# A change to a kernel

A Trainium2 kernel in raw Bass. Each change is traced through the code before it is run; then its result is given, and at the end why.

## The inputs

From the reference program:

~~~python
D_MODEL = 1024
BATCH = 1
SEQ = 1024
DEPTH = 1
CTX_LEN = 256
GRID_W = 64
DN_HEADS = 4
DN_DK = 128
DN_DV = 128
SSM_HEADS = 8
SSM_P = 64
SSM_N = 128
SSM_G = 2
CHUNK = 64
CONV_K = 3
N_EXPERTS = 16
EC_CAPACITY_FACTOR = 2
D_EXPERT = 512
EPS = 1e-6
DN_QK = DN_HEADS * DN_DK
DN_VW = DN_HEADS * DN_DV
SSM_DI = SSM_HEADS * SSM_P
SSM_BC = SSM_G * SSM_N
D_MIX = DN_VW + SSM_DI
CONV_SPLITS = (DN_QK, DN_QK, DN_VW, SSM_DI, SSM_BC, SSM_BC)
CONV_CH = sum(CONV_SPLITS)
REST_SPLITS = (DN_VW, SSM_DI, 2 * DN_HEADS, 2 * DN_HEADS, 2 * SSM_HEADS)
D_IN_PROJ = CONV_CH + sum(REST_SPLITS)
kernel_name = "hybrid_dit_deltanet_ssd_ecmoe"
_drawn_inputs = setup_inputs
def setup_inputs(seed: int = 0) -> dict:
    key = jax.random.key(seed)
    ks = jax.random.split(key, 24)
    f32 = jnp.float32
    def nrm(k, shape, scale):
        return jax.random.normal(k, shape, f32) * scale
    def a_log(k, shape):
        return jnp.log(jax.random.uniform(k, shape, f32, 1.0, 16.0))
    def dt_bias(k, shape):
        dt = jnp.exp(jax.random.uniform(k, shape, f32, float(np.log(1e-3)), float(np.log(1e-1))))
        return dt + jnp.log(-jnp.expm1(-dt))
    return {
        "x": nrm(ks[0], (BATCH, SEQ, D_MODEL), 1.0),
        "c": nrm(ks[1], (BATCH, D_MODEL), 1.0),
        "ctx": nrm(ks[2], (BATCH, CTX_LEN, D_MODEL), 1.0),
        "c_ctx": nrm(ks[3], (D_MODEL,), 1.0),
        "ada_w": nrm(ks[4], (DEPTH, D_MODEL, 6 * D_MODEL), 0.3 * D_MODEL ** -0.5),
        "ada_b": nrm(ks[5], (DEPTH, 6 * D_MODEL), 0.02),
        "norm_g": 1.0 + nrm(ks[6], (DEPTH, 4, D_MODEL), 0.1),
        "w_in": nrm(ks[7], (DEPTH, D_MODEL, D_IN_PROJ), D_MODEL ** -0.5),
        "conv_w": nrm(ks[8], (DEPTH, CONV_CH, CONV_K, CONV_K), 1.0 / CONV_K),
        "conv_b": nrm(ks[9], (DEPTH, CONV_CH), 0.02),
        "dn_A_log": a_log(ks[10], (DEPTH, 2, DN_HEADS)),
        "dn_dt_bias": dt_bias(ks[11], (DEPTH, 2, DN_HEADS)),
        "dn_norm_g": 1.0 + nrm(ks[12], (DEPTH, DN_DV), 0.1),
        "ssm_A_log": a_log(ks[13], (DEPTH, 2, SSM_HEADS)),
        "ssm_dt_bias": dt_bias(ks[14], (DEPTH, 2, SSM_HEADS)),
        "ssm_D": 1.0 + nrm(ks[15], (DEPTH, SSM_HEADS), 0.1),
        "ssm_norm_g": 1.0 + nrm(ks[16], (DEPTH, SSM_DI), 0.1),
        "w_out": nrm(ks[17], (DEPTH, D_MIX, D_MODEL), D_MIX ** -0.5),
        "router_w": nrm(ks[18], (DEPTH, D_MODEL, N_EXPERTS), D_MODEL ** -0.5),
        "exp_w_gate": nrm(ks[19], (DEPTH, N_EXPERTS, D_MODEL, D_EXPERT), D_MODEL ** -0.5),
        "exp_w_up": nrm(ks[20], (DEPTH, N_EXPERTS, D_MODEL, D_EXPERT), D_MODEL ** -0.5),
        "exp_w_down": nrm(ks[21], (DEPTH, N_EXPERTS, D_EXPERT, D_MODEL), D_EXPERT ** -0.5),
    }
def setup_inputs(seed=0):
    import zlib
    import numpy as np
    out = dict(_drawn_inputs(seed))
    spreads = {}
    factors = {'ctx': 31.077,
     'c_ctx': 33.638,
     'conv_b': 3.783,
     'dn_A_log': 3.173,
     'dn_norm_g': 3.249,
     'ssm_D': 30.134,
     'ssm_A_log': 3.371,
     'ssm_dt_bias': 2.968,
     'ssm_norm_g': 3.802}
    for name, (base, spread) in spreads.items():
        noise = np.random.default_rng([zlib.crc32(name.encode()), seed]).standard_normal(out[name].shape)
        drawn = base * np.exp(spread * noise) if base else spread * noise
        out[name] = jnp.asarray(drawn.astype(out[name].dtype))
    for name, factor in factors.items():
        out[name] = (out[name] * factor).astype(out[name].dtype)
    return out
~~~

## The kernel

This version passes the check below. Parts that the changes do not touch are left out, as marked.

~~~python
from contextlib import ExitStack
import concourse.bass as bass
from concourse import mybir
P = 128
F32 = mybir.dt.float32
U32 = mybir.dt.uint32
ALU = mybir.AluOpType
ACT = mybir.ActivationFunctionType
AX = mybir.AxisListType
EPS = 1e-6
NEG = -1.0e30
def hybrid_block(nc, x, c, ctx, c_ctx, ada_w, ada_b, norm_g, w_in, conv_w, conv_b, dn_A_log, dn_dt_bias,
                 dn_norm_g, ssm_A_log, ssm_dt_bias, ssm_D, ssm_norm_g, w_out, router_w,
                 exp_w_gate, exp_w_up, exp_w_down, out):
    T, D = x.shape[1:]
    TC = ctx.shape[1]
    DN_H, DK, SSM_H, SSM_P, SSM_G, GW = 4, 128, 8, 64, 2, 64
    KD = D // P
    NL, NC = T // P, TC // P
    NT = NL + NC
    TA = T + TC
# ... lines 22 to 24 left out
    GR = T // GW
    QK = DN_H * DK
    DI = SSM_H * SSM_P
    CONV_CH = conv_w.shape[1]
# ... lines 29 to 31 left out
    OFF_Z = CONV_CH
# ... lines 33 to 35 left out
    BL = 32
    NB = P // BL
    assert CAP == P and NGATE == 2 * (2 * DN_H + SSM_H) and D == 8 * P and QK == 512 and DI == 512
    def dram(name, shape):
        return nc.dram_tensor(name, shape, F32, kind="Internal").ap()
    zt_dram = dram("zt_dram", (DN_H, P, T))
    z_dram = dram("z_dram", (NL, P, DI))
    scan_dram = dram("scan_dram", (2, NL, P, QK + DI))
    h2_dram = dram("h2_dram", (T, D))
    y_dram = dram("y_dram", (T, D))
# ... lines 46 to 49 left out
    kb_dram = dram("kb_dram", (NT, DN_H, NB, BL * BL))
    qk_dram = dram("qk_dram", (NL, P, QK))
    kt_dram = dram("kt_dram", (NT, P, QK))
    xy_dram = dram("xy_dram", (2, 2, NT, DN_H, NB, BL * BL))
    with ExitStack() as es:
# ... lines 55 to 57 left out
        def sem(name):
            if name not in sems:
                sems[name] = es.enter_context(nc.semaphore(name))
            return sems[name]
        ident = sb("ident", [P, P])
        ones = sb("ones", [P, P])
# ... lines 64 to 70 left out
        silu_c = sb("silu_c", [P, KD, 2])
        mods = sb("mods", [P, 6 * KD, 2])
# ... lines 73 to 88 left out
        AREA = 49664
        arena = sb("arena", [P, AREA])
# ... lines 91 to 99 left out
        BT = take(SSM_G * TA).rearrange("p (h t) -> p h t", h=SSM_G)
        CT = take(SSM_G * T).rearrange("p (h t) -> p h t", h=SSM_G)
        VT0 = at[0]
        vtok = take(NT * QK).rearrange("p (t n) -> p t n", t=NT)
        XT0 = at[0]
# ... lines 105 to 115 left out
        CIN0 = at[0]
# ... lines 117 to 120 left out
        ctmp = take(TA)
        STG0 = at[0]
        stage = [take(QK) for _ in range(2)]
        g32, b32 = (take(2 * BL).rearrange("p (d n) -> p d n", d=2) for _ in range(2))
        g32c, b32c = take(BL), take(BL)
        zero = arena[:, 49152:49152 + 512]
        assert at[0] <= 49152
        LB = 256
# ... lines 129 to 152 stand in the diff
        ada_k = ada_w.rearrange("a (k p) n -> (a p) k n", p=P)
        w_k = w_in.rearrange("a (k p) n -> (a p) k n", p=P)
        rw_k = router_w.rearrange("a (k p) n -> (a p) k n", p=P)
        taps_k = conv_w.rearrange("a (m p) i j -> (a p) m (i j)", p=P)
        NAB = 2 * D // 512
        tiles = []
        for i in range(DN_H):
            tiles.append((OFF_K + i * P, "k", i, True))
        for i in range(SSM_G):
            tiles.append((OFF_B + i * P, "B", i, True))
        for i in range(DN_H):
            tiles.append((OFF_Q + i * P, "q", i, False))
        for i in range(SSM_G):
# ... lines 166 to 177 stand in the diff
        def n_conv(m):
# ... lines 179 to 187 stand in the diff
            return [(0, 512), (512, 512)] + ([(1024, TC)] if tiles[m][3] else [])
        jobs = [[] for _ in range(NM + 1)]
        jobs[1] += [("grow", 0, 0), ("grow", 1, 0)]
        for m in range(1, NM + 1):
            kind, i = tiles[m - 1][1:3]
# ... lines 193 to 196 left out
            elif kind == "zs":
                jobs[m] += [("ztok", m - 1, part) for part in range(2)]
        for i in range(DN_H):
            jobs[i + 3] += [("ktok", i, part) for part in range(len(XG))]
        for t in range(NT):
            jobs[M_K3 + 3 + t // 2] += [("kk", t, 0)]
        for t in range(NL):
# ... lines 204 to 211 stand in the diff
                AUX[job] = len(AUX)
        N_AUX = len(AUX)
        hflat = arena[:, W0:W0 + NT * D]
        beta_f = beta[:].rearrange("p t d h -> p t (d h)")
        def heads(ap, h=DN_H):
            return ap.rearrange("p (h n) -> p h n", h=h)
# ... lines 218 to 223 left out
        def cols(t, n=1):
            return slice(t * P, (t + n) * P)
        at[0] = W0
        L4 = DN_H * P
        E, AT, Xd, Yd, W, Y, Q, kgT, qgT, QE, ktail, R, U, S = ([] for _ in range(14))
# ... lines 229 to 277 left out
        def pe_scan(pe):
            mm = nc.tensor.matmul
# ... lines 280 to 388 left out
        def act_scan(act):
            a = nc.scalar.activation
            def decay(step):
                d, n = step
                act.wait_ge(sem("s_de"), turn(d, n + 1))
                a(flat(E[d]), flat(E[d]), ACT.Exp).then_inc(sem("s_ee"), 1)
            def decay8(step):
                d, n = step
                act.wait_ge(sem("s_d8"), turn(d, nl(step) + 1))
                a(flat(E8[d]), flat(E8[d]), ACT.Exp).then_inc(sem("s_e8"), 1)
# ... lines 399 to 414 left out
            def evac(src, dst, step, after, name):
                d, n = step
                act.wait_ge(sem(after[0]), after[1])
                a(flat(dst), src[:], ACT.Copy).then_inc(sem(name), 1)
            for s in range(-2, 2 * NS):
# ... lines 420 to 433 left out
                if lat(own):
# ... lines 435 to 438 left out
                    a(ost[d][:, 0:QK], bC[d][:], ACT.Copy).then_inc(sem("s_o"), 1)
# ... lines 440 to 444 left out
        def dve_scan(dve, link):
# ... lines 446 to 464 left out
            def block_p(step):
                d, n = step
                dve.wait_ge(sem("s_blk"), part(4, step, 2))
                v.tensor_tensor(Y[d], Yd[d], heads(bA[d][:]), ALU.subtract).then_inc(sem("s_py"), 1)
            def block_y(step):
                d, n = step
                dve.wait_ge(sem("s_blk"), part(4, step, 4))
                v.tensor_tensor(Y[d], Y[d], heads(bA[d][:]), ALU.add).then_inc(sem("s_py"), 1)
            def rest(step):
                d, n = step
                dve.wait_ge(sem("s_ks"), turn(d, n))
                v.tensor_tensor(flat(R[d]), vtok[:, tile_of(step), :], bB[d][:], ALU.subtract).then_inc(sem("s_r"), 1)
# ... lines 477 to 579 left out
                p.memset(flat(AT[d]), 0.0).then_inc(sem("zero"), 1)
                p.memset(flat(XY[d]), 0.0).then_inc(sem("zero"), 1)
# ... lines 582 to 648 left out
                    sp_.wait_ge(sem("zero"), 1 + 2 * (s + 3))
# ... lines 650 to 713 left out
        ORD = [NL // 2 - 1 - t // 2 if t % 2 == 0 else NL // 2 + t // 2 for t in range(NL)]
        def scan_over(eng):
            eng.wait_ge(sem("y_zero"), 32 * NL)
# ... lines 717 to 755 left out
                    sp_.wait_ge(sem("y_zero"), 32 * NL)
# ... lines 757 to 767 left out
        def pe_tail(pe):
            mm, tr = nc.tensor.matmul, nc.tensor.transpose
# ... lines 770 to 863 left out
        def act_tail(act):
            a = nc.scalar.activation
            scan_over(act)
            def sqrt_of(src, dst, n, name, c):
                a(dst, src, ACT.Sqrt, scale=1.0 / n, bias=eps1[:]).then_inc(sem(name), c)
# ... lines 869 to 925 left out
            a(aff, aff, ACT.Exp).then_inc(sem("lexp"), 1)
            act.wait_ge(sem("affps"), 1)
            for h in range(2):
                a(affT[:, h * 512:(h + 1) * 512], ps[2 + h][0:E_N, :], ACT.Copy).then_inc(sem("lexp"), 1)
            for e in range(E_N + 1):
# ... lines 931 to 938 left out
                if e >= 1:
                    s = (e - 1) % 2
                    act.wait_ge(sem("hidps"), e)
                    a(hidT[s], heads(ps[4][:]), ACT.Copy).then_inc(sem("hidT"), 1)
                if e < E_N:
                    s = e % 2
                    act.wait_ge(sem("gu"), e + 1)
                    a(hid[s], ps[2][:], ACT.Silu).then_inc(sem("sg"), 1)
# ... lines 947 to 952 left out
        def dve_tail(dve, link):
# ... lines 954 to 962 left out
            def front(t):
# ... lines 964 to 970 left out
                v.tensor_tensor(fb[s][:, QK:D], fb[s][:, QK:D], zb_[s], ALU.mult).then_inc(sem("merged"), 1)
# ... lines 972 to 985 left out
            def back_sum(t):
                s = t % 2
                dve.wait_ge(sem("bsq"), 5 * t + 2)
                v.tensor_tensor(sm[s][:, 2:3], sm[s][:, 0:1], sm[s][:, 1:2], ALU.add).then_inc(sem("msum"), 1)
            def back_x2(t):
# ... lines 991 to 993 left out
                for h in range(2):
                    hs_ = slice(h * 512, (h + 1) * 512)
                    ins = v.scalar_tensor_tensor(x2[:, ORD[t], hs_], ps[2 + 2 * s + h][:], sm[s][:, 2:3], rowv[:, 0, hs_],
# ... lines 997 to 999 left out
                v.tensor_tensor(x2[:, ORD[t], :], x2[:, ORD[t], :], xr[s], ALU.add).then_inc(sem("x2"), 1)
            def back_h2(t):
# ... lines 1002 to 1008 left out
                v.tensor_tensor(h2[s], h2[s], rowv[:, 2, :], ALU.add).then_inc(sem("h2"), 1)
# ... lines 1010 to 1030 left out
            v.tensor_tensor(aff, aff, bc(lmax, E_N), ALU.subtract).then_inc(sem("route"), 1)
# ... lines 1032 to 1056 left out
            for t in range(NL):
# ... lines 1058 to 1060 left out
                v.tensor_tensor(yt[:, t, :], yt[:, t, :], x2[:, t, :], ALU.add).then_inc(sem("fin"), 1)
        def pool_tail(pool):
# ... lines 1063 to 1070 left out
            pool.wait_ge(sem("y_zero"), 32 * NL)
# ... lines 1072 to 1077 left out
            for e in range(E_N):
# ... lines 1079 to 1084 left out
                p.indirect_dma_start(y_dram, bass.IndirectOffsetOnAxis(ap=idxT[:, e:e + 1], axis=0), ye[e % 2], None,
                                     compute_op=ALU.add).then_inc(sem("y_sc"), 16)
# ... lines 1087 to 1100 left out
        def staged(job):
            n = [0, 0]
            for k, j in enumerate([j for m in range(NM + 1) for j in jobs[m] if j[0] in ("kk", "qk")]):
                if j == job:
                    return k % 2, n[k % 2]
                n[k % 2] += 16 * (1 + NB) if j[0] == "kk" else 16
            return n
        N_STAGED = staged(None)
        def tile_cols(m, n):
            i = tiles[m][2]
            return slice(i * n, (i + 1) * n)
        @block.sync
        def _(sp_):
            for dst, src in small:
                sp_.dma_start(dst, src).then_inc(sem("small_in"), 16)
# ... lines 1116 to 1122 left out
            for t in range(NT):
                src = x_t[t] if t < NL else ctx_t[t - NL]
                sp_.dma_start(xall[:, t, :], src).then_inc(sem(f"tile_in{t // 2}"), 16)
            sp_.dma_start(wring[0][:, :, 0:NGATE], w_k[:, :, OFF_GATE:OFF_GATE + NGATE]).then_inc(sem("w_in0"), 16)
            def late_load(b):
                if b < 2:
                    sp_.wait_ge(sem("kst_out0"), 16 * DN_H // 2)
# ... lines 1130 to 1163 stand in the diff
                if m + 1 >= NW:
                    sp_.wait_ge(sem("w_used"), m + 1 - NW + 1)
                col = tiles[m][0]
                sp_.dma_start(wring[s], w_k[:, :, col:col + P]).then_inc(sem(f"w_in{s}"), 16)
                mj = m - 4
                for kind, i, part in (jobs[mj] if mj >= 0 else []):
                    if kind == "grow" and i == 0:
                        sp_.wait_ge(sem("aux_used"), AUX[(kind, i, part)] + 1)
# ... lines 1172 to 1175 left out
                    elif kind == "grow":
                        sp_.wait_ge(sem("aux_used"), AUX[(kind, i, part)] + 1)
                        sp_.dma_start(bd_dram.rearrange("w r p -> r w p"), bst.rearrange("r (w p) -> r w p", w=2))\
                            .then_inc(sem("g_out"), 16)
                    elif kind == "ktok" and part == len(XG) - 1:
                        sp_.wait_ge(sem("aux_used"), AUX[(kind, i, part)] + 1)
                        sp_.dma_start(kt_dram[:, :, cols(i)].rearrange("t p c -> p t c"), kst[i % 2])\
                            .then_inc(sem(f"kst_out{i % 2}"), 16)
                    elif kind == "kk":
                        sp_.wait_ge(sem("aux_used"), AUX[(kind, i, part)] + 1)
                        st = staged((kind, i, part))[0]
                        sp_.dma_start(kk_dram[i], stage[st]).then_inc(sem(f"stg_out{st}"), 16)
                        for b in range(NB):
# ... lines 1189 to 1227 stand in the diff
            s = (m + 1) % NW
            eng.wait_ge(sem(f"w_in{s}"), 16 * ((m + 1) // NW + 1))
        @block.gpsimd
        def _(pool):
            p = nc.gpsimd
            chain = [0]
            def link(ins):
                chain[0] += 1
                ins.then_inc(sem("pool_chain"), 1)
                pool.wait_ge(sem("pool_chain"), chain[0])
            p.memset(ident[:], 0.0).then_inc(sem("c1"), 1)
            p.memset(ones[:], 1.0).then_inc(sem("c1"), 1)
# ... lines 1240 to 1242 left out
            p.affine_select(out=ident[:], in_=ident[:], compare_op=ALU.not_equal, fill=1.0,
                            base=0, pattern=[[-1, P]], channel_multiplier=1).then_inc(sem("c1"), 1)
            for d, s in ((0, 1), (1, -1)):
                p.affine_select(out=neg_mask[:, d, :], in_=neg_mask[:, d, :], compare_op=ALU.is_ge,
                                fill=NEG, base=0, pattern=[[s, P]], channel_multiplier=-s)\
                    .then_inc(sem("c1"), 1)
                p.affine_select(out=cum_mask[:, d, :], in_=cum_mask[:, d, :], compare_op=ALU.is_ge,
                                fill=0.0, base=0, pattern=[[s, P]], channel_multiplier=-s)\
                    .then_inc(sem("c1"), 1)
            p.memset(zero, 0.0).then_inc(sem("zero"), 1)
            for m in range(NM):
                kind, i, has_ctx = tiles[m][1:]
                if kind in ("k", "q"):
                    n = i + 1 if kind == "k" else DN_H + i + 1
                    dst = {"k": kT, "q": qT}[kind][:, i, :]
# ... lines 1258 to 1270 stand in the diff
            link(p.affine_select(out=zc, in_=zc, compare_op=ALU.is_ge, fill=0.0, base=-1,
                                 pattern=[[-1, BL], [1, BL]], channel_multiplier=0))
# ... lines 1273 to 1287 stand in the diff
                link(p.tensor_tensor(zc[:, j + 1:BL, 0:j + 1], zc[:, j + 1:BL, 0:j + 1], tm, ALU.subtract))
            link(p.affine_select(out=zc, in_=zc, compare_op=ALU.is_ge, fill=0.0, base=0,
                                 pattern=[[1, BL], [-1, BL]], channel_multiplier=0))
# ... lines 1291 to 1298 stand in the diff
            pool.wait_ge(sem("w_used"), NM + 1)
            pool.wait_ge(sem("aux_used"), N_AUX)
            pool.wait_ge(sem("xy_out"), 64)
            pool_scan(pool)
            pool_tail(pool)
        @block.tensor
        def _(pe):
            mm, tr = nc.tensor.matmul, nc.tensor.transpose
            pe.wait_ge(sem("c1"), 5)
            pe.wait_ge(sem("small_in"), 16 * len(small))
            nc.tensor.transpose(ps[0][:, 0:NV], vrows, ident[0:NV, 0:NV]).then_inc(sem("vT"), 1)
            nc.tensor.matmul(ps[1][:, 0:56], ones[0:1, :], srow[0:1, :], start=True, stop=True)\
                .then_inc(sem("vT"), 1)
            pe.wait_ge(sem("silu_c"), 2)
# ... lines 1313 to 1347 left out
            for m in range(NM + 1):
# ... lines 1349 to 1369 left out
                for job in jobs[m]:
                    kind, i, part = job
                    aux = AUX[job]
                    if aux >= 2:
                        pe.wait_ge(sem("aux_used"), aux - 1)
                    bank = ps[6 + aux % 2]
# ... lines 1376 to 1386 left out
                    elif kind == "norm":
                        pe.wait_ge(sem("silu"), n_conv(i) + 1)
                        o, w = parts_of(i)[part]
                        last = mm(bank[:, 0:w], ones[:], ctmp[:, o:o + w], start=True, stop=True)
                    elif kind == "tok":
                        pe.wait_ge(sem("silu"), n_conv(i) + 1)
                        src = BT[:, tiles[i][2], :] if tiles[i][1] == "B" else ctmp
                        t0, nt = XG[part]
                        for q in range(nt):
                            last = tr(bank[:, cols(q)], src[:, cols(t0 + q)], ident[:])
# ... lines 1397 to 1403 stand in the diff
                        for q in range(nt):
                            last = tr(bank[:, cols(q)], kT[:, i, cols(t0 + q)], ident[:])
                    elif kind == "kk":
                        pe.wait_ge(sem("nrm_mul"), DN_H)
                        for h in range(DN_H):
                            last = mm(bank[:, cols(h)], kT[:, h, cols(i)], kT[:, h, cols(i)], start=True, stop=True)
                    elif kind == "qk":
                        pe.wait_ge(sem("nrm_mul"), 2 * DN_H)
                        for h in range(DN_H):
                            last = mm(bank[:, cols(h)], kT[:, h, cols(i)], qT[:, h, cols(i)], start=True, stop=True)
                    elif kind == "cb":
                        pe.wait_ge(sem("silu"), n_conv(M_Z0))
                        for q in range(2):
                            for g in range(SSM_G):
# ... lines 1418 to 1426 stand in the diff
            pe.wait_ge(sem("aux_used"), N_AUX)
            pe_scan(pe)
            pe_tail(pe)
        @block.scalar
        def _(act):
# ... lines 1432 to 1435 left out
            for j, v0 in enumerate((V_C, V_CC)):
                nc.scalar.activation(silu_c[:, :, j], vcols[:, v0:v0 + KD], ACT.Silu).then_inc(sem("silu_c"), 1)
# ... lines 1438 to 1459 left out
            nc.scalar.activation(beta_f, beta_f, ACT.Exp).then_inc(sem("g_act"), 1)
            nc.scalar.activation(gb[:], gb[:], ACT.Exp).then_inc(sem("g_act"), 1)
# ... lines 1462 to 1466 left out
            nc.scalar.activation(eG[:], G[:], ACT.Exp).then_inc(sem("g_act"), 1)
            nc.scalar.activation(eGt[:], gb[:], ACT.Exp).then_inc(sem("g_act"), 1)
            nc.scalar.activation(wtail[:], ga[:], ACT.Exp).then_inc(sem("g_act"), 1)
            for m in range(NM + 1):
# ... lines 1471 to 1479 stand in the diff
                    w = TA if has_ctx else T
                    act.wait_ge(sem("conv"), n_conv(mm) + 1)
# ... lines 1482 to 1488 stand in the diff
                    if kind in ("k", "q"):
                        ins.then_inc(sem("silu_kq"), 1)
# ... lines 1491 to 1496 stand in the diff
                    if ci == 0:
                        act.wait_ge(sem("pad"), 4)
                    if tiles[m][1] == "v" and tiles[m][2] == 0:
                        act.wait_ge(sem("pad"), 8)
                    if ci >= 2:
                        act.wait_ge(sem("conv"), ci - 1)
                    if tiles[m][3]:
                        a(cin_c[ci % 2][:, 1:1 + TC], ps[3 * (m % 2) + 2][:, 0:TC], ACT.Copy).then_inc(sem("cin_c"), 1)
# ... lines 1505 to 1508 left out
                elif m < NM:
                    zi = n_z(m)
                    act.wait_ge(sem("w_used"), m + 2)
                    if zi in (2, 3):
# ... lines 1513 to 1525 stand in the diff
                    bank = ps[6 + aux % 2]
                    act.wait_ge(sem("aux"), aux + 1)
                    if kind == "grow" and i == 0:
                        last = a(gst, bank[0:NT * GD, :], ACT.Copy)
                    elif kind == "grow":
                        last = a(bst, bank[0:NT * 2 * DN_H, 0:2 * P], ACT.Copy)
                    elif kind == "norm":
                        isk = tiles[i][1] == "k"
                        o, w = parts_of(i)[part]
                        last = a(ctmp[:, o:o + w], bank[:, 0:w], ACT.Sqrt, scale=1.0 if isk else float(DK),
                                 bias=(eps1 if isk else eps_q)[:])
                    elif kind == "tok":
# ... lines 1538 to 1552 stand in the diff
                            act.wait_ge(sem(f"kst_out{i % 2}"), 16 * (i // 2))
                        last = a(kst[i % 2][:, t0:t0 + nt, :], bank[:, 0:nt * P].rearrange("p (t c) -> p t c", c=P), ACT.Copy)
                    elif kind in ("kk", "qk"):
                        st, out_ = staged(job)
                        if out_:
                            act.wait_ge(sem(f"stg_out{st}"), out_)
                        last = a(stage[st], bank[:], ACT.Copy)
                    elif kind == "cb":
# ... lines 1561 to 1568 stand in the diff
        def _(dve):
            chain = [0]
            def link(ins):
                chain[0] += 1
                ins.then_inc(sem("dve_chain"), 1)
                dve.wait_ge(sem("dve_chain"), chain[0])
# ... lines 1575 to 1590 left out
            v.scalar_tensor_tensor(gain1[:], mods[:, KD:2 * KD, :], 1.0,
                                   vcols[:, V_NG:V_NG + KD].unsqueeze(2).to_broadcast([P, KD, 2]),
                                   ALU.add, ALU.mult).then_inc(sem("vcols"), 1)
# ... lines 1594 to 1604 left out
            for d in range(2):
                a0, t0 = 2 * DN_H + d * DN_H, 4 * DN_H + d * SSM_H
                for g0, n, c0 in ((0, DN_H, a0), (DN_H, SSM_H, t0)):
                    ins = v.tensor_tensor(ga[:, :, d, g0:g0 + n], gates[:, :, c0:c0 + n],
# ... lines 1609 to 1619 left out
            v.tensor_scalar(Gf, gbf, 1.0, None, ALU.add).then_inc(sem("g_dve"), 1)
# ... lines 1621 to 1629 left out
            v.scalar_tensor_tensor(ga[:].rearrange("p t d g -> p t (d g)"), sp[:].rearrange("p t d g -> p t (d g)"),
                                   -1.0, gneg[:].rearrange("p d g -> p (d g)").unsqueeze(1)
                                   .to_broadcast([P, NT, 2 * GD]), ALU.mult, ALU.mult).then_inc(sem("g_dve"), 1)
# ... lines 1633 to 1636 left out
            v.tensor_tensor(gaf, gbf, Gf, ALU.subtract).then_inc(sem("g_dve"), 1)
# ... lines 1638 to 1641 left out
            for d in range(2):
                for w, src in enumerate((beta[:, :, d, :], G[:, :, d, 0:DN_H])):
                    v.tensor_copy(bd2[:, w, d], src).then_inc(sem("g_dve"), 1)
            dve.wait_ge(sem("taps_in"), 32)
            def conv(m):
                col, kind, i, has_ctx = tiles[m]
                ci = n_conv(m)
                tp = taps[:, col // P, :]
                acc = cacc[ci % 2]
                accg = acc[:, 0:T].rearrange("p (r c) -> p r c", c=GW)
# ... lines 1652 to 1658 stand in the diff
                    for j in (1, 2):
                        link(v.scalar_tensor_tensor(acc[:, T:TA], cin_c[ci % 2][:, j:j + TC], tp[:, 3 + j:4 + j],
                                                    acc[:, T:TA], ALU.mult, ALU.add))
                dve.wait_ge(sem("pfree"), m + 1)
                link(v.tensor_scalar(accg, cin_l[ci % 2][:, 0:GR, 0:GW], tp[:, 0:1], None, ALU.mult))
                for j in range(1, 9):
                    ins = v.scalar_tensor_tensor(accg, cin_l[ci % 2][:, j // 3:j // 3 + GR, j % 3:j % 3 + GW],
                                                 tp[:, j:j + 1], accg, ALU.mult, ALU.add)
                    if j < 8:
                        link(ins)
                    if j == 4 and m >= 1 and tiles[m - 1][1] in ("k", "q"):
                        w = TA if tiles[m - 1][3] else T
                        dve.wait_ge(sem("aux_used"), AUX[("norm", m - 1, len(parts_of(m - 1)) - 1)] + 1)
                        v.reciprocal(ctmp[:, 0:w], ctmp[:, 0:w]).then_inc(sem("nrm_rec"), 1)
# ... lines 1673 to 1720 stand in the diff
            dve_tail(dve, link)
def kernel(**inputs):
    import concourse.bacc as bacc
    import numpy as np
# ... lines 1725 to 1736 left out
~~~

## The check

Each version is built for the chip and then run in the instruction-level simulator with its race detector on. The run must end, and the outputs must be finite and agree with the reference within bounds. A version can fail by a data race, a semaphore race, a deadlock, NaN or inf, wrong values, a read of memory that it has not written, or a refusal by the build. The simulator fills memory that was never written with NaN and refuses most reads of bytes that still belong to an earlier tile. The race detector takes semaphore waits and drains, with what follows from them, as order. Queue order serves between TensorE's matmuls and transposes, except in the row-tile case below; on another engine it does not order a compute instruction's write after an earlier compute instruction's read, whatever the distance. It also counts as data races, when nothing orders them, two engines on one PSUM bank and 32-partition quadrant, reads included; two matmuls from different row tiles of one tiling mode into one bank and quadrant; and two Pool instructions in which different Q7 cores both read or both write the same 16 partitions, the cores being counted from each operand's start partition. A wait on an engine's compute instruction covers its earlier compute instructions. Most reads of SBUF or PSUM bytes last written under another tensor's name are refused, padding included.

## Change 1, to the kernel above

~~~diff
--- before.py
+++ after.py
@@ -129,24 +129,24 @@
         NLB = 4 * D // LB
         lring = [arena[:, XT0 + i * KD * LB:XT0 + (i + 1) * KD * LB].rearrange("p (k n) -> p k n", k=KD)
                  for i in range(2)]
-        lsum = arena[:, VT0:VT0 + NLB * LB].rearrange("p (b n) -> p b n", b=NLB)
+        lsum = [arena[:, o:o + LB] for o in [CIN0 + i * LB for i in range(4)] + [VT0 + i * LB for i in range(NLB - 4)]]
         gst = arena[0:NT * GD, VT0 + 4096:VT0 + 4096 + 512]
         bst = arena[0:NT * 2 * DN_H, VT0 + 4096 + 512:VT0 + 4096 + 768]
         bd2 = arena[:, VT0 + 4096 + 768:VT0 + 4096 + 928].rearrange("p (w d t h) -> p w d t h", w=2, d=2, h=DN_H)
         kst = [arena[:, XT0 + i * NT * P:XT0 + (i + 1) * NT * P].rearrange("p (t n) -> p t n", t=NT) for i in range(2)]
         def square(ap):
             return ap.rearrange("p (j i) -> p j i", i=BL)
-        z_f = arena[:, XT0:XT0 + 2048].rearrange("p (d f) -> p d f", d=2)
-        yo_f = arena[:, XT0 + 2048:XT0 + 4096].rearrange("p (d f) -> p d f", d=2)
+        z_f = arena[:, VT0:VT0 + 2048].rearrange("p (d f) -> p d f", d=2)
+        yo_f = arena[:, VT0 + 2048:VT0 + 4096].rearrange("p (d f) -> p d f", d=2)
         tmp_f = arena[:, CIN0 + 2048:CIN0 + 2560]
         tmpc = arena[:, CIN0 + 2560:CIN0 + 2816]
-        kb_f = arena[:, CIN0:CIN0 + 1024]
-        kb1_f = arena[:, STG0:STG0 + 1024]
+        kb_f = arena[:, XT0 + 2560:XT0 + 3584]
+        x1_f = arena[:, STG0:STG0 + 1024]
         zc_f = arena[0:2 * BL, VT0 + 4096:VT0 + 5120]
         dc_f = arena[0:2 * BL, XT0 + 4096:XT0 + 5120]
         kbc_f = arena[0:2 * BL, CIN0 + 1024:CIN0 + 2048]
         zbuf = [cacc[i][:, 0:T] for i in range(2)]
-        ztok = ctmp[:, 0:T].rearrange("p (t n) -> p t n", t=NL)
+        ztok = [ctmp[:, 0:T].rearrange("p (t n) -> p t n", t=NL), arena[:, 48128:48128 + T].rearrange("p (t n) -> p t n", t=NL)]
         ps = [es.enter_context(nc.psum_tensor(f"ps{i}", [P, 512], F32)) for i in range(8)]
         x_t = x.rearrange("a (t p) d -> (a t) p d", p=P)
         ctx_t = ctx.rearrange("a (t p) d -> (a t) p d", p=P)
@@ -166,12 +166,13 @@
             tiles.append((OFF_C + i * P, "C", i, False))
         for i in range(QK // P):
             tiles.append((OFF_Z + i * P, "zd", i, False))
-        for i in range(DI // P):
+        for i in range(DI // P - 1):
             tiles.append((OFF_Z + QK + i * P, "zs", i, False))
         for i in range(QK // P):
             tiles.append((OFF_V + i * P, "v", i, True))
         for i in range(DI // P):
             tiles.append((OFF_X + i * P, "x", i, True))
+        tiles.append((OFF_Z + QK + DI - P, "zs", DI // P - 1, False))
         NM = len(tiles)
         def is_conv(m):
             return tiles[m][1] not in ("zd", "zs")
@@ -179,9 +180,11 @@
             return sum(is_conv(j) for j in range(m))
         def n_z(m):
             return m - n_conv(m)
+        def z_slot(m):
+            return n_z(m) % 2 if m < NM - 1 else 0
         def n_kq(m):
             return sum(tl[1] in "kq" for tl in tiles[:m])
-        M_K3, M_Q3, M_Z0 = 3, 9, 12
+        M_K3, M_Q3, M_Z0, M_V0 = 3, 9, 12, 19
         XG = [(0, 4), (4, 4), (8, 2)]
         assert NL == 8 and NC == 2
         def parts_of(m):
@@ -204,8 +207,8 @@
             jobs[M_Q3 + 3 + t // 2] += [("qk", t, 0)]
         for t in range(NL // 2):
             jobs[M_Q3 + 4 + t] += [("cb", t, 0)]
-        for b in range(2):
-            jobs[M_Z0 + 7 + b] += [("late", b, 0)]
+        for b in range(4):
+            jobs[M_V0 + min(b, 2)] += [("late", b, 0)]
         AUX = {}
         for m in range(NM + 1):
             for job in jobs[m]:
@@ -1130,34 +1133,40 @@
                     sp_.wait_ge(sem("kst_out1"), 16 * DN_H // 2)
                 else:
                     sp_.wait_ge(sem("late"), b - 1)
+                if b == 1:
+                    sp_.wait_ge(sem("blk_dve"), 2)
                 sp_.dma_start(lring[b % 2], ada_k[:, :, NAB * 512 + b * LB:NAB * 512 + (b + 1) * LB])\
                     .then_inc(sem(f"ada_in{b % 2 + 1}"), 16)
             def batch_loads():
                 for i in range(2):
                     sp_.wait_ge(sem(f"stg_out{i}"), 16 * (1 + NB) * NT // 2)
                 sp_.wait_ge(sem("g_out"), 80)
-                sp_.wait_ge(sem("conv"), n_conv(NM) - 8)
                 bd = bd_dram.rearrange("w (d r) (b i) -> w d (r b) i", d=2, i=BL)
                 R0 = NL * DN_H * NB
+                for d in range(2):
+                    sp_.dma_start(g32[:, d], bd[1, d, 0:R0]).then_inc(sem("bin"), 16)
+                    sp_.dma_start(b32[:, d], bd[0, d, 0:R0]).then_inc(sem("bin"), 16)
+                sp_.dma_start(kb_f, kb_dram[0:NL].rearrange("t h b f -> (t h b) f")).then_inc(sem("bin"), 16)
                 for d in range(2):
                     pp = slice(BL * d, BL * (d + 1))
                     sp_.dma_start(g32c[pp], bd[1, d, R0:]).then_inc(sem("bin_c"), 16)
                     sp_.dma_start(b32c[pp], bd[0, d, R0:]).then_inc(sem("bin_c"), 16)
+            def batch_loads_ctx():
+                sp_.wait_ge(sem("conv"), n_conv(M_Z0))
+                for d in range(2):
+                    pp = slice(BL * d, BL * (d + 1))
                     sp_.dma_start(kbc_f[pp], kb_dram[NL:NT].rearrange("t h b f -> (t h b) f")).then_inc(sem("bin_c"), 16)
-                    sp_.dma_start(g32[:, d], bd[1, d, 0:R0]).then_inc(sem("bin"), 16)
-                    sp_.dma_start(b32[:, d], bd[0, d, 0:R0]).then_inc(sem("bin"), 16)
-                sp_.dma_start(kb_f, kb_dram[0:NL].rearrange("t h b f -> (t h b) f")).then_inc(sem("bin"), 16)
             def batch_out_ctx():
-                sp_.wait_ge(sem("blk_pool"), 3)
+                sp_.wait_ge(sem("blk_pool"), 2)
                 for d in range(2):
                     pp = slice(BL * d, BL * (d + 1))
                     xo = (zc_f, kbc_f)[d]
                     for x_, src in ((0, xo[pp]), (1, dc_f[pp])):
                         sp_.dma_start(xy_dram[d, x_, NL:NT].rearrange("t h b f -> (t h b) f"), src).then_inc(sem("xyc_out"), 16)
             def batch_out():
-                sp_.wait_ge(sem("blk_dve"), 3)
+                sp_.wait_ge(sem("blk_dve"), 4)
                 for d in range(2):
-                    for x_, src in ((0, z_f[:, 0] if d == 0 else kb1_f), (1, yo_f[:, d])):
+                    for x_, src in ((0, z_f[:, 0] if d == 0 else x1_f), (1, yo_f[:, d])):
                         sp_.dma_start(xy_dram[d, x_, 0:NL].rearrange("t h b f -> (t h b) f"), src).then_inc(sem("xy_out"), 16)
             for m in range(NM):
                 s = (m + 1) % NW
@@ -1189,39 +1198,27 @@
                             rows = slice(BL * b, BL * (b + 1))
                             sp_.dma_start(kb_dram[i, :, b].rearrange("h (j i) -> j h i", i=BL),
                                           heads(stage[st])[rows, :, rows]).then_inc(sem(f"stg_out{st}"), 16)
-                    elif kind == "qk":
-                        sp_.wait_ge(sem("aux_used"), AUX[(kind, i, part)] + 1)
-                        st = staged((kind, i, part))[0]
-                        sp_.dma_start(qk_dram[i], stage[st]).then_inc(sem(f"stg_out{st}"), 16)
-                    elif kind == "ztok" and part == 1:
-                        sp_.wait_ge(sem("aux_used"), AUX[(kind, i, part)] + 1)
-                        sp_.dma_start(z_dram[:, :, tile_cols(i, P)].rearrange("t p c -> p t c"), ztok)\
-                            .then_inc(sem("ztok_out"), 16)
-                if mj >= 0 and tiles[mj][1] == "zd":
-                    zi = n_z(mj)
-                    sp_.wait_ge(sem("zact"), zi + 1)
-                    sp_.dma_start(zt_dram[tiles[mj][2]], zbuf[zi % 2]).then_inc(sem(f"zb_out{zi % 2}"), 16)
-                if m == M_K3 + 9:
+                if m == M_K3 + 11:
+                    batch_loads()
+                if m == M_K3 + 12:
                     late_load(0)
+                    batch_loads_ctx()
+                if m == M_Z0 + 6:
                     late_load(1)
-                if m == M_K3 + 12:
-                    batch_loads()
+                if m == M_Z0 + 9:
+                    batch_out()
+                    late_load(2)
+                    late_load(3)
                 if m == M_Z0 + 10:
                     batch_out_ctx()
-                if m == M_Z0 + 12:
-                    batch_out()
-                if M_Z0 + 3 <= m < M_Z0 + 7:
-                    for b in range(4 * (m - M_Z0 - 3) + 2, min(4 * (m - M_Z0 - 3) + 6, NLB)):
+                if M_Z0 + 10 <= m < M_Z0 + 13:
+                    for b in range(4 * (m - M_Z0 - 9), 4 * (m - M_Z0 - 8)):
                         late_load(b)
-            y_zero_t = y_dram.rearrange("(t p) d -> t p d", p=P)
-            sp_.wait_ge(sem("zero"), 1)
-            for t in range(NL):
-                for h in range(2):
-                    sp_.dma_start(y_zero_t[t, :, h * 512:(h + 1) * 512], zero).then_inc(sem("y_zero"), 16)
             sp_.wait_ge(sem("w_used"), NM + 1)
             sp_.wait_ge(sem("aux_used"), N_AUX)
             sp_.wait_ge(sem("xyc_out"), 64)
             sp_.wait_ge(sem("xy_out"), 64)
+            sp_.wait_ge(sem("ztok_out"), 16 * DI // P)
             sp_scan(sp_)
             sp_tail(sp_)
         def arrived(eng, m):
@@ -1258,13 +1255,19 @@
                     pool.wait_ge(sem("nrm_rec"), n)
                     p.tensor_tensor(dst, dst, ctmp[:, 0:TA if has_ctx else T], ALU.mult)\
                         .then_inc(sem("nrm_mul"), 1)
+                if m == 0:
+                    y_zero_t = y_dram.rearrange("(t p) d -> t p d", p=P)
+                    pool.wait_ge(sem("zero"), 1)
+                    for t in range(NL):
+                        for h in range(2):
+                            pool.dma_start(y_zero_t[t, :, h * 512:(h + 1) * 512], zero).then_inc(sem("y_zero"), 16)
             C2 = 2 * BL
             dc, zc = square(dc_f), square(zc_f)
             pool.wait_ge(sem("bin_c"), 96)
             link(p.tensor_tensor(dc, g32c[0:C2].unsqueeze(1).to_broadcast([C2, BL, BL]),
                                  g32c[0:C2].unsqueeze(2).to_broadcast([C2, BL, BL]), ALU.subtract))
             p.tensor_scalar(dc_f, dc_f, 0.0, None, ALU.min).then_inc(sem("blk_pool"), 1)
-            pool.wait_ge(sem("blk_exp"), 1)
+            pool.wait_ge(sem("blk_exp"), 2)
             link(p.tensor_tensor(dc, dc, b32c[0:C2].unsqueeze(2).to_broadcast([C2, BL, BL]), ALU.mult))
             p.tensor_tensor(zc_f[0:BL], dc_f[0:BL], kbc_f[0:BL], ALU.mult)
             link(p.tensor_tensor(zc_f[BL:C2][:, ::-1], dc_f[BL:C2], kbc_f[BL:C2], ALU.mult))
@@ -1273,15 +1276,6 @@
             link(p.memset(zc_f[:, ::BL + 1], 1.0))
             for j in range(BL - 1):
                 n = BL - 1 - j
-                if j == BL // 2:
-                    kb, kb1 = square(kb_f), square(kb1_f)
-                    pool.wait_ge(sem("bin"), 80)
-                    for i in range(2):
-                        pool.wait_ge(sem(f"stg_out{i}"), N_STAGED[i])
-                    link(p.affine_select(out=kb1, in_=kb, compare_op=ALU.is_ge, fill=0.0, base=-1,
-                                         pattern=[[1, BL], [-1, BL]], channel_multiplier=0))
-                    p.affine_select(out=kb, in_=kb, compare_op=ALU.is_ge, fill=0.0, base=-1,
-                                    pattern=[[-1, BL], [1, BL]], channel_multiplier=0).then_inc(sem("blk_pool"), 1)
                 tm = tmpc[0:C2, 0:n * (j + 1)].rearrange("p (i c) -> p i c", c=j + 1)
                 link(p.tensor_tensor(tm, zc[:, j, j + 1:BL].unsqueeze(2).to_broadcast([C2, n, j + 1]),
                                      zc[:, j, 0:j + 1].unsqueeze(1).to_broadcast([C2, n, j + 1]), ALU.mult))
@@ -1291,8 +1285,8 @@
             p.tensor_copy(kbc_f[BL:C2], zc_f[BL:C2][:, ::-1])
             p.tensor_copy(dc[0:BL], zc[0:BL].rearrange("p i c -> p c i"))
             p.tensor_copy(dc[BL:C2], zc[BL:C2].rearrange("p i c -> p c i")[:, ::-1, ::-1]).then_inc(sem("blk_pool"), 1)
-            pool.wait_ge(sem("blk_pool"), 3)
-            pool.wait_ge(sem("blk_dve"), 2)
+            pool.wait_ge(sem("blk_pool"), 2)
+            pool.wait_ge(sem("blk_dve"), 3)
             z4 = z_f.rearrange("p d (i c) -> p d i c", c=BL)
             p.affine_select(out=z4, in_=z4, compare_op=ALU.is_ge, fill=0.0, base=0,
                             pattern=[[0, 2], [1, BL], [-1, BL]], channel_multiplier=0).then_inc(sem("blk_pool"), 1)
@@ -1397,7 +1391,7 @@
                     elif kind == "ztok":
                         pe.wait_ge(sem("zact"), n_z(i) + 1)
                         for q in range(4):
-                            last = tr(bank[:, cols(q)], zbuf[n_z(i) % 2][:, cols(4 * part + q)], ident[:])
+                            last = tr(bank[:, cols(q)], zbuf[z_slot(i)][:, cols(4 * part + q)], ident[:])
                     elif kind == "ktok":
                         pe.wait_ge(sem("nrm_mul"), i + 1)
                         t0, nt = XG[part]
@@ -1418,9 +1412,9 @@
                                 last = mm(bank[:, cols(2 * q + g)], BT[:, g, cols(2 * i + q)], CT[:, g, cols(2 * i + q)],
                                           start=True, stop=True)
                     elif kind == "late":
-                        pe.wait_ge(sem("late"), NLB // 2 * (i + 1))
-                        for q in range(16):
-                            last = mm(bank[:, q:q + 1], lsum[:, 8 * i + q // 2, (q % 2) * P:(q % 2 + 1) * P], ones[:, 0:1],
+                        pe.wait_ge(sem("late"), NLB // 4 * (i + 1))
+                        for q in range(8):
+                            last = mm(bank[:, q:q + 1], lsum[4 * i + q // 2][:, (q % 2) * P:(q % 2 + 1) * P], ones[:, 0:1],
                                       start=True, stop=True)
                     last.then_inc(sem("aux"), 1)
             pe.wait_ge(sem("pfree"), NM)
@@ -1471,9 +1465,6 @@
                 if m == M_Z0 + 2:
                     act.wait_ge(sem("blk_pool"), 1)
                     a(dc_f, dc_f, ACT.Exp).then_inc(sem("blk_exp"), 1)
-                if m == M_Z0 + 7:
-                    act.wait_ge(sem("blk_dve"), 1)
-                    a(yo_f, yo_f, ACT.Exp).then_inc(sem("blk_exp"), 1)
                 if m >= 1 and is_conv(m - 1):
                     mm = m - 1
                     col, kind, i, has_ctx = tiles[mm]
@@ -1482,7 +1473,7 @@
                     if n_kq(mm):
                         act.wait_ge(sem("nrm_mul"), n_kq(mm))
                     if kind == "v" and i == 0:
-                        act.wait_ge(sem("ztok_out"), 16 * DI // P)
+                        act.wait_ge(sem("ztok_out"), 16 * (DI // P - 1))
                     dst = ctmp[:, 0:w] if kind in ("v", "x") else {"k": kT, "q": qT, "B": BT, "C": CT}[kind][:, i, 0:w]
                     bcol = vcols[:, V_CB + col // P:V_CB + col // P + 1]
                     ins = a(dst, cacc[n_conv(mm) % 2][:, 0:w], ACT.Silu, bias=bcol)
@@ -1491,6 +1482,9 @@
                         act.wait_ge(sem("silu_kq"), n_kq(mm) + 1)
                         ins = a(ctmp[:, 0:w], dst, ACT.Square)
                     ins.then_inc(sem("silu"), 1)
+                if m == M_Z0:
+                    act.wait_ge(sem("blk_dve"), 1)
+                    a(yo_f, yo_f, ACT.Exp).then_inc(sem("blk_exp"), 1)
                 if m < NM and is_conv(m):
                     ci = n_conv(m)
                     act.wait_ge(sem("w_used"), m + 2)
@@ -1513,13 +1507,15 @@
                         act.wait_ge(sem(f"zb_out{zi % 2}"), 16)
                     elif zi in (4, 5):
                         act.wait_ge(sem(f"zb_out{zi % 2}"), 32)
-                    elif zi >= 6:
+                    elif zi == 6:
                         act.wait_ge(sem("aux"), AUX[("ztok", m - 2, 1)] + 1)
                     for gi in range(2):
-                        last = a(zbuf[zi % 2][:, gi * 512:(gi + 1) * 512], ps[3 * (m % 2) + gi][:], ACT.Silu)
+                        last = a(zbuf[z_slot(m)][:, gi * 512:(gi + 1) * 512], ps[3 * (m % 2) + gi][:], ACT.Silu)
                     last.then_inc(sem("zact"), 1)
                     act.wait_ge(sem("zact"), zi + 1)
                     act.sem_inc(sem("pfree"), 1)
+                    if tiles[m][1] == "zd":
+                        act.dma_start(zt_dram[tiles[m][2]], zbuf[z_slot(m)]).then_inc(sem(f"zb_out{zi % 2}"), 16)
                 for job in jobs[m]:
                     kind, i, part = job
                     aux = AUX[job]
@@ -1538,15 +1534,14 @@
                         t0, nt = XG[part]
                         if tiles[i][1] == "v" and tiles[i][2] == 0 and part == 0:
                             act.wait_ge(sem("xyc_out"), 64)
-                        if tiles[i][1] == "x" and tiles[i][2] == 0 and part == 0:
                             act.wait_ge(sem("xy_out"), 64)
                         dst = {"v": vtok, "x": xtok, "B": Btok}[tiles[i][1]]
                         last = a(dst[:, t0:t0 + nt, tile_cols(i, P)],
                                  bank[:, 0:nt * P].rearrange("p (t c) -> p t c", c=P), ACT.Copy)
                     elif kind == "ztok":
-                        if part == 0 and tiles[i][2] > 0:
+                        if part == 0 and 0 < tiles[i][2] < DI // P - 1:
                             act.wait_ge(sem("ztok_out"), 16 * tiles[i][2])
-                        last = a(ztok[:, 4 * part:4 * part + 4, :], heads(bank[:]), ACT.Copy)
+                        last = a(ztok[i == NM - 1][:, 4 * part:4 * part + 4, :], heads(bank[:]), ACT.Copy)
                     elif kind == "ktok":
                         t0, nt = XG[part]
                         if i >= 2 and part == 0:
@@ -1561,8 +1556,15 @@
                         last = a(BT[:, :, cols(2 * i, 2)].rearrange("p g (q n) -> p q g n", q=2),
                                  bank[:].rearrange("p (q g n) -> p q g n", q=2, g=SSM_G), ACT.Copy)
                     elif kind == "late":
-                        last = a(mods[:, 2 * KD + 16 * i:2 * KD + 16 * (i + 1), 0], bank[:, 0:16], ACT.Copy)
+                        last = a(mods[:, 2 * KD + 8 * i:2 * KD + 8 * (i + 1), 0], bank[:, 0:8], ACT.Copy)
                     last.then_inc(sem("aux_used"), 1)
+                    if kind == "qk":
+                        act.wait_ge(sem("aux_used"), aux + 1)
+                        act.dma_start(qk_dram[i], stage[st]).then_inc(sem(f"stg_out{st}"), 16)
+                    elif kind == "ztok" and part == 1:
+                        act.wait_ge(sem("aux_used"), aux + 1)
+                        act.dma_start(z_dram[:, :, tile_cols(i, P)].rearrange("t p c -> p t c"), ztok[i == NM - 1])\
+                            .then_inc(sem("ztok_out"), 16)
             act_scan(act)
             act_tail(act)
         @block.vector
@@ -1652,7 +1654,7 @@
                 if ci >= 2:
                     dve.wait_ge(sem("silu"), ci - 1)
                 if kind == "v" and i < 2:
-                    dve.wait_ge(sem("aux"), AUX[("ztok", M_Z0 + 6 + i, 1)] + 1)
+                    dve.wait_ge(sem("aux"), AUX[("ztok", M_Z0 + 6 - i, 1)] + 1)
                 if has_ctx:
                     dve.wait_ge(sem("cin_c"), sum(tiles[j][3] for j in range(m + 1)))
                     link(v.tensor_scalar(acc[:, T:TA], cin_c[ci % 2][:, 0:TC], tp[:, 3:4], None, ALU.mult))
@@ -1673,48 +1675,61 @@
                 ins.then_inc(sem("conv"), 1)
             for m in range(M_Z0):
                 conv(m)
-            for b in range(NLB):
+            def late(b):
                 blk = lring[b % 2]
                 dve.wait_ge(sem(f"ada_in{b % 2 + 1}"), 16 * (b // 2 + 2))
-                link(v.tensor_scalar(lsum[:, b], blk[:, 0, :], silu_c[:, 0, 0:1], None, ALU.mult))
+                if b == 4:
+                    dve.wait_ge(sem("xy_out"), 64)
+                link(v.tensor_scalar(lsum[b], blk[:, 0, :], silu_c[:, 0, 0:1], None, ALU.mult))
                 for k in range(1, KD):
-                    ins = v.scalar_tensor_tensor(lsum[:, b], blk[:, k, :], silu_c[:, k, 0:1], lsum[:, b], ALU.mult, ALU.add)
+                    ins = v.scalar_tensor_tensor(lsum[b], blk[:, k, :], silu_c[:, k, 0:1], lsum[b], ALU.mult, ALU.add)
                     if k < KD - 1:
                         link(ins)
                 ins.then_inc(sem("late"), 1)
             yo4 = yo_f.rearrange("p d (j i) -> p d j i", i=BL)
             z4 = z_f.rearrange("p d (j i) -> p d j i", i=BL)
             dve.wait_ge(sem("bin"), 80)
-            dve.wait_ge(sem("late"), NLB)
-            link(v.tensor_tensor(yo4, g32.unsqueeze(2).to_broadcast([P, 2, BL, BL]),
-                                 g32.unsqueeze(3).to_broadcast([P, 2, BL, BL]), ALU.subtract))
+            gd = (g32[:, 0], g32[:, 1][:, ::-1])
+            bd = (b32[:, 0], b32[:, 1][:, ::-1])
+            for d in range(2):
+                ins = v.tensor_tensor(yo4[:, d], gd[d].unsqueeze(1).to_broadcast([P, BL, BL]),
+                                      gd[d].unsqueeze(2).to_broadcast([P, BL, BL]), ALU.subtract)
+            link(ins)
             v.tensor_scalar(yo_f, yo_f, 0.0, None, ALU.min).then_inc(sem("blk_dve"), 1)
-            dve.wait_ge(sem("blk_exp"), 2)
-            link(v.tensor_tensor(yo4, yo4, b32.unsqueeze(3).to_broadcast([P, 2, BL, BL]), ALU.mult))
-            dve.wait_ge(sem("blk_pool"), 2)
-            v.tensor_tensor(z_f[:, 0], yo_f[:, 0], kb_f, ALU.mult)
-            link(v.tensor_tensor(z_f[:, 1][:, ::-1], yo_f[:, 1], kb1_f, ALU.mult))
-            link(v.memset(z_f[:, :, ::BL + 1], 1.0))
-            for j in range(BL - 1):
+            dve.wait_ge(sem("blk_exp"), 1)
+            for d in range(2):
+                ins = v.tensor_tensor(yo4[:, d], yo4[:, d], bd[d].unsqueeze(2).to_broadcast([P, BL, BL]), ALU.mult)
+            link(ins)
+            v.tensor_tensor(yo_f[:, 0], yo_f[:, 0], kb_f, ALU.mult)
+            ins = v.tensor_tensor(yo_f[:, 1], yo_f[:, 1], kb_f[:, ::-1], ALU.mult)
+            ins.then_inc(sem("blk_dve"), 1)
+            dve.wait_ge(sem("blk_dve"), 2)
+            for d in range(2):
+                ins = v.tensor_scalar(z4[:, d], yo4[:, d].rearrange("p j i -> p i j"), -1.0, None, ALU.mult)
+            link(ins)
+            v.memset(z_f[:, :, ::BL + 1], 1.0)
+            for j in range(1, BL - 1):
                 n = BL - 1 - j
-                tm = tmp_f[:, 0:2 * n * (j + 1)].rearrange("p (d i c) -> p d i c", d=2, c=j + 1)
-                link(v.tensor_tensor(tm, z4[:, :, j, j + 1:BL].unsqueeze(3).to_broadcast([P, 2, n, j + 1]),
-                                     z4[:, :, j, 0:j + 1].unsqueeze(2).to_broadcast([P, 2, n, j + 1]), ALU.mult))
-                ins = v.tensor_tensor(z4[:, :, j + 1:BL, 0:j + 1], z4[:, :, j + 1:BL, 0:j + 1], tm, ALU.subtract)
+                tm = tmp_f[:, 0:2 * n * j].rearrange("p (d i c) -> p d i c", d=2, c=j)
+                link(v.tensor_tensor(tm, yo4[:, :, j, j + 1:BL].unsqueeze(3).to_broadcast([P, 2, n, j]),
+                                     z4[:, :, j, 0:j].unsqueeze(2).to_broadcast([P, 2, n, j]), ALU.mult))
+                ins = v.tensor_tensor(z4[:, :, j + 1:BL, 0:j], z4[:, :, j + 1:BL, 0:j], tm, ALU.subtract)
                 if j < BL - 2:
                     link(ins)
             ins.then_inc(sem("blk_dve"), 1)
-            dve.wait_ge(sem("blk_dve"), 2)
+            late(0)
+            dve.wait_ge(sem("blk_pool"), 3)
+            v.tensor_copy(x1_f, z_f[:, 1][:, ::-1])
+            v.tensor_copy(yo4[:, 0], z4[:, 0].rearrange("p i c -> p c i"))
+            v.tensor_copy(yo4[:, 1], z4[:, 1].rearrange("p i c -> p c i")[:, ::-1, ::-1]).then_inc(sem("blk_dve"), 1)
+            for b in range(1, NLB):
+                late(b)
+            dve.wait_ge(sem("aux"), AUX[("late", 0, 0)] + 1)
             dve.wait_ge(sem("xyc_out"), 64)
             for i in range(2):
                 v.memset(cin_l[i], 0.0).then_inc(sem("pad"), 1)
                 v.memset(cin_c[i], 0.0).then_inc(sem("pad"), 1)
-            conv(M_Z0 + 8)
-            dve.wait_ge(sem("blk_pool"), 4)
-            v.tensor_copy(kb1_f, z_f[:, 1][:, ::-1])
-            v.tensor_copy(yo4[:, 0], z4[:, 0].rearrange("p i c -> p c i"))
-            v.tensor_copy(yo4[:, 1], z4[:, 1].rearrange("p i c -> p c i")[:, ::-1, ::-1]).then_inc(sem("blk_dve"), 1)
-            for m in range(M_Z0 + 9, NM):
+            for m in range(M_V0, NM - 1):
                 conv(m)
             dve.wait_ge(sem("g_dve"), 9)
             dve_scan(dve, link)
~~~

### Trace

1. The diff, in order.
- `lsum` becomes a list: blocks 0-3 at CIN0, 4-15 at VT0. `z_f`/`yo_f` move to VT0, `kb_f` to XT0+2560. `kb1_f` becomes `x1_f`, still STG0:STG0+1024. `ztok` gains a second buffer at 48128.
- The last "zs" tile moves to the end. `z_slot` and `M_V0` = 19 are new.
- "late" jobs become four: `jobs[19]`, `[20]`, `[21]`, `[21]`.
- Sync: batch and late loads are re-timed. The qk, ztok and zt DMAs move to ScalarE, and the y zeroing moves to Pool.
- Pool: the kb masks go, with their `bin` and `stg_out` waits. `blk_pool` counts to 3.
- PE: "late" has 8 columns per job, and "ztok" uses `z_slot`.
- ScalarE: the yo exp now runs at m=12, before the dc exp. The xy_out wait moves to the v0 tok job.
- VectorE: the batch solve precedes the late blocks. New waits sit on `blk_dve`, `xy_out` and `aux`.

2. Tile indices: k 0-3, B 4-5, q 6-9, C 10-11, zd 12-15, zs 16-18, v 19-22, x 23-26, zs 27. NM = 28, so `M_V0` = 19 is right. Tile 27 has n_z = 7 and z_slot 0. It writes cacc[0], last used by tile 25 (ci 18). A tok transpose waits for tile 25's silu, but the lines placing the tok jobs are left out, so that order is not formed here. Tile 18 (zi 6, slot 0) waits for tile 16's transpose. v0 (cacc[0]) waits for `ztok` 18 and v1 (cacc[1]) for 17, which match their slots.

3. Does `ztok[1]` at 48128 meet ctmp? After STG0 come 1024+128+64 = 1216 elements, and the assert gives STG0+1216 <= 49152, so STG0 <= 47936. ctmp ends at STG0, below 48128. Only stage or g32-type bytes can overlap, and `zero` starts at 49152. ctmp is clear.

4. zbuf DMAs: `act.wait_ge(sem("zact"), zi + 1)` precedes `act.dma_start(zt_dram...)`. Tiles 16 and 17 wait `zb_out` 32, two DMAs per slot. Closed by those waits.

5. Exp order. ScalarE at m=12 waits `blk_dve` 1, and VectorE needs `bin` 80 = 5 DMAs of 16 (g32, b32 twice, kb_f). Sync issues these at m=14 after `stg_out` 16*5*5 = 400, which needs only the kk jobs, the last in `jobs[10]`. Pool's `bin_c` 96 = 4+2 DMAs comes by sync m=15. Nothing there needs ScalarE past m=11, so no cycle is found.

6. kb_f at XT0+2560..3584 lies beyond kst (2*1280 = 2560) and overlaps lring[1] (2048..4096). `late_load(1)` waits `blk_dve` 2, raised by the last product reading kb_f. `late_load(0)` waits both kst_out counts. These overlaps close.

7. Solve algebra. For d=0, yo4[j,i] = g[i]-g[j], clipped, exponentiated, multiplied by b[i] and kb. z4 is its negated transpose and the diagonal is 1. At j=1, n=30 and tm has 60 elements. At j=15, n=16 and tm has 2*16*15 = 480. At j=30, n=1 and it has 60. All fit in tmp_f's 512. The unlinked memset touches z_f's diagonal; the first tm reads z4[:,:,1,0:1], off-diagonal. The j=1 update writes columns 0:1 from row 2, also off-diagonal. No fault shows.

8. Who guards the bytes of `x1_f`? They are exactly stage[0] and stage[1]. The removed Pool code had `pool.wait_ge(sem(f"stg_out{i}"), N_STAGED[i])` before the first write there. Now VectorE writes: `v.tensor_copy(x1_f, z_f[:, 1][:, ::-1])`. The qk jobs t=6,7 sit in `jobs[15]`, since M_Q3+3+3 = 15. ScalarE fills stage[0] and stage[1] with them, then issues `act.dma_start(qk_dram[i], stage[st])...stg_out`. Full counts are 400+4*16 = 464 per stage.

9. Does another VectorE wait imply 464, or even ScalarE's m=15?
- `bin` 80: sync had waited 400 only.
- `blk_exp` 1: ScalarE m=12.
- `late(0)`: `ada_in1` 32, issued at sync m=15, after kst_out and aux jobs of mj <= 11. Its `w_used` wait concerns tile 15-NW at latest, which cannot require ScalarE's m=15.
- `blk_pool` 3: Pool waited `bin_c` 96, `blk_exp` 2 (ScalarE m=14, before its jobs), `blk_pool` 2 and `blk_dve` 3.
None covers the t=6,7 copies at m=15, nor the DMAs reading the stages. Their +16 on `stg_out` is met by no wait ahead of the x1_f write. The Trainium skill's DMA page says data has landed only once the full completion count arrives, so issue order is no substitute. In practice the DMAs probably finish during the long solve, but time is not order for the detector. The write of x1_f races with the qk stage writes and DMA reads.

10. Does the aux chain at m=19 run? `jobs[19]` = ztok(18,0), ztok(18,1), late 0, with aux a-2, a-1, a. PE's late 0 waits `aux_used` >= a-1, so ztok(18,0) must be evacuated by ScalarE in its m=19 jobs. Before those jobs, ScalarE stops at `act.wait_ge(sem("pad"), 8)` for v0. VectorE raises pads 5-8 only after `dve.wait_ge(sem("aux"), AUX[("late", 0, 0)] + 1)`. That closes a cycle: ScalarE waits for pad, VectorE for late 0, PE for ScalarE. This hangs on every schedule.

11. Late loads 12-15 are issued at sync m=24, after `w_used` >= 26-NW, while VectorE needs all sixteen before padding. NW is left out, so this second possible stall is not scored.

12. lsum 4 waits `xy_out` 64, so overwriting z_f at VT0 is ordered. late 0-3 at CIN0 run after the solve; tmp_f at CIN0+2048 is clear of them. Pool zeroing reads `zero` after its wait.

13. Ranking: two faults stand. The cycle at m=19 is certain but comes after the sixteen late blocks. The x1_f write comes earlier, before `late(1)`, and no printed wait orders it, so the detector meets the stage conflict while the program still advances. If races were reported only after a completed run, the hang would show instead. The forecast is a data race first, with the deadlock behind it.

Verdict before the run: it fails with a data race (chance of passing: 2 in 100).

### Result

The version failed with a data race.

~~~text
RaceCondition: Single-core race (core 0)
WRITE(arena) without proper synchronization with prior op READ(arena) that updates stg_out0 to 464, but this WRITE only waited on stg_out0 >= 416. The prior op is SDMA packets on HWDGE queue of Activation (qActDynamicHW) engines 0,1,2,3,4,5,6,7,8,9,10,11,12,13,14,15 (#12 on engine 0).
Prior Instruction I-5695 : ACT DMACopy wait:S[aux_used]>=59 out=[dt.float32@qk_dram_set+393216:[[512, 128], [1, 512]]] in=[dt.float32@arena_set+47692:[[49664, 128], [1, 512]]] queue=qActDynamicHW mode=Copy oob_is_err=True cce_op=AluOpType.bypass single_packet=False ant_dge_precooked=True  update:S[stg_out0]+=16
Current Instruction I-7299 : DVE TensorCopy wait:S[blk_pool]>=3 out=[dt.float32@arena_set+47692:[[49664, 128], [1, 1024]]] in=[dt.float32@arena_set+15871:[[49664, 128], [-1, 1024]]] 
~~~

## Trying a fix

Steps 8 and 9 found this: I-7299 copies into `x1_f` at 47692, stage[0], knowing `stg_out0` 416, while the qk DMA I-5695 ends at 464. VectorE must wait for `N_STAGED`. Steps 10 and 11 name the stalls behind it, repaired by earlier late jobs and loads.

~~~diff
--- before.py
+++ after.py
@@ -209,5 +209,5 @@
             jobs[M_Q3 + 4 + t] += [("cb", t, 0)]
         for b in range(4):
-            jobs[M_V0 + min(b, 2)] += [("late", b, 0)]
+            jobs[M_V0 - (b == 0)] += [("late", b, 0)]
         AUX = {}
         for m in range(NM + 1):
@@ -1208,11 +1208,8 @@
                 if m == M_Z0 + 9:
                     batch_out()
-                    late_load(2)
-                    late_load(3)
+                    for b in range(2, NLB):
+                        late_load(b)
                 if m == M_Z0 + 10:
                     batch_out_ctx()
-                if M_Z0 + 10 <= m < M_Z0 + 13:
-                    for b in range(4 * (m - M_Z0 - 9), 4 * (m - M_Z0 - 8)):
-                        late_load(b)
             sp_.wait_ge(sem("w_used"), NM + 1)
             sp_.wait_ge(sem("aux_used"), N_AUX)
@@ -1720,4 +1717,6 @@
             late(0)
             dve.wait_ge(sem("blk_pool"), 3)
+            for i in range(2):
+                dve.wait_ge(sem(f"stg_out{i}"), N_STAGED[i])
             v.tensor_copy(x1_f, z_f[:, 1][:, ::-1])
             v.tensor_copy(yo4[:, 0], z4[:, 0].rearrange("p i c -> p c i"))
~~~

Both stages are drained at 464, which ScalarE reaches at m=15 without VectorE. Late job 0 in `jobs[18]` precedes the pad wait; jobs 1 to 3 in `jobs[19]` read `lsum` before v0 tokens likely overwrite it in `vtok`. All late loads leave sync at m=21, so none needs tile 20. The remaining risks are the unknown NW and the last `ztok` buffer against left-out scan writes; passing is somewhat likelier than not. Chance of passing: 62 in 100.

The patched version passed the check.

The run confirms a version with all three hunks together, not run on a chip; no hunk was tested alone. The `N_STAGED` waits cure the race. The forecast's "All late loads leave sync at m=21" is false: load 0 leaves at m=15, load 1 at m=18. Its words that ScalarE reaches m=15 "without VectorE" are false too: ScalarE waits at m=12 for `blk_dve` 1, but VectorE raises that before its new waits, so that wait closes no cycle. Sync now holds later weight loads and `batch_out_ctx()` until `late` reaches 14. What the try assumes of NW and of the tok placement rests on left-out lines.

## Why change 1 failed

A DMA may still be reading its source until its semaphore has the full count, so where the DMA was issued by ScalarE or Sync, an engine that writes those bytes next needs a wait for that count, made before the write or implied by another wait. This comes from the Trainium skill's DMA page. In the original kernel Pool's `N_STAGED` waits protected both stages before the first write of `kb1_f`.

A chip is exposed too, since nothing there holds the copy back while the DMA reads; whether timing would spare a given execution was not tested.

The trace in hindsight. The forecast was right. Steps 8 and 9 decided it: the deleted `N_STAGED` wait, the full total, and `blk_exp` 2 lying before the m=14 jobs.

One step has a false detail. Step 7 says that `yo4[j,i]` is multiplied by b[i]; `bd[d].unsqueeze(2)` varies with the first index, so the factor is b[j], as in the original. The verdict does not rest on it.

Of the copies, step 9 names only the "t=6,7 copies"; the copies of tiles 4 and 5 and the DMAs of tiles 2 to 5 are uncovered as well. Step 3 names the stage bytes but does not follow them: with STG0 at 47692, `ztok[1]` at 48128 overlaps the stages and `x1_f`. ScalarE's earlier `xy_out` 64 wait orders that for `x1_f`; once VectorE has the `N_STAGED` waits, it does so for the last stage DMAs too.

Step 10's cycle follows from the printed lines, but no run showed it. The patched version lacks it, because late 0 is now in `jobs[18]`, whose jobs ScalarE runs before the pad wait of m=19. The trace also passes over late jobs 1 to 3: in `jobs[20]` and `jobs[21]` they likely come after v0's tok copies have overwritten `lsum` in `vtok`; that rests on a left-out line. Step 2's tok placement and step 11's NW rest on left-out lines too and stay open.

To carry over. When a change deletes a block on one engine and another engine becomes the first writer of the same bytes, list each wait in the deleted block and find, for each earlier access to those bytes, a wait or an explicit drain before the new write that covers it, directly or through another wait; for a DMA issued by ScalarE or Sync that means a wait for its full completion count.
